# Hybrid SSM and dilated-attention block with gated convolutional feed-forward network

A Trainium2 kernel in Tile, and a series of changes to it. Each change is traced through the code, then its result is given.

The kernel runs an SSM phase, a dilated-attention phase, a gated mix, and then `ffn`, which holds the output projection, a convolutional up-projection with a Gelu gate, and a down-projection, with a layer norm after each residual. In the mix and `ffn`, each fp32 matmul operand is cut into a high and a low F32R half, mostly by `split`, and three matmuls per term accumulate in PSUM. Weights stream through `load_w` into the `ring` pool, with three slots each for the tags `raw`, `hi` and `lo`. The down-projection takes row tiles in groups (0, 1, 2), (3, 4, 5), (6, 7), accumulates over 22 values of `k` in eight one-slot PSUM pools `po`, and keeps the last five weights in `lw`. Dependencies on tiles and the release of slots order the engines.

## The inputs

The reference program's inputs, by name, type and shape:

~~~text
x: float32 [1, 1024, 1024]
positions: int32 [1, 1024]
w_in: float32 [1, 1024, 4864]
b_in: float32 [1, 4864]
ssm_lam_re: float32 [1, 2, 32, 64]
ssm_lam_im: float32 [1, 2, 32, 64]
ssm_log_dt: float32 [1, 2, 32]
ssm_b_re: float32 [1, 2, 32, 64, 16]
ssm_b_im: float32 [1, 2, 32, 64, 16]
ssm_c_re: float32 [1, 2, 32, 16, 64]
ssm_c_im: float32 [1, 2, 32, 16, 64]
ssm_d: float32 [1, 512]
w_glu_v: float32 [1, 512, 1024]
w_glu_g: float32 [1, 512, 1024]
w_attn_br: float32 [1, 256, 1024]
w_out: float32 [1, 1024, 1024]
ln1_g: float32 [1, 1024]
ln1_b: float32 [1, 1024]
w_up: float32 [1, 1024, 5632]
conv_w: float32 [1, 3, 5632]
conv_b: float32 [1, 5632]
w_down: float32 [1, 2816, 1024]
ln2_g: float32 [1, 1024]
ln2_b: float32 [1, 1024]
~~~

## The kernel

This version passes the check below. Parts that the changes do not touch are left out, as marked.

~~~python
import math
from contextlib import ExitStack
import numpy as np
import concourse.bass as bass
from concourse import mybir
F32 = mybir.dt.float32
F32R = mybir.dt.float32r
I32 = mybir.dt.int32
AF = mybir.ActivationFunctionType
ALU = mybir.AluOpType
PSUM = bass.MemoryType.PSUM
DRAM = bass.MemoryType.DRAM
P = 128
S = 1024
D = 1024
KT = 8
NG = 32
NST = 64
NCH = 16
SSMW = 512
HD = 64
NFF = 22
ALPHA = 2.0 ** 0.25
EPS = 1e-5
RMAGIC = 12582912.0
NEG = -1e30
TCK = {"schedule_with_timeline_sim": True}
DILS = (1, 4, 16)
LAG = 3
GATES0 = 8
KEEP = 5
def _parts(value, bits, n):
    out, rest = [], value
    for _ in range(n - 1):
        e = math.floor(math.log2(abs(rest))) - bits + 1
        p = math.floor(rest / 2.0 ** e) * 2.0 ** e
        out.append(p)
        rest -= p
    out.append(float(np.float32(rest)))
    return out
PI_PARTS = _parts(math.pi, 8, 4)
TWO_PI_PARTS = [2.0 * p for p in PI_PARTS]
INV_PI = float(np.float32(1.0 / math.pi))
INV_2PI = float(np.float32(0.5 / math.pi))
TWO_PI_DN = float(np.nextafter(np.float32(2.0 * math.pi), np.float32(0)))
if TWO_PI_DN * 0.5 > math.pi:
    TWO_PI_DN = float(np.nextafter(np.float32(TWO_PI_DN), np.float32(0)))
PI_DN = float(np.nextafter(np.float32(math.pi), np.float32(0)))
_OUTS = [((S, D), "float32")]
# ... lines 50 to 67 left out
def prepare(inp):
# ... lines 69 to 77 left out
    def ftiles(m):
        n = m.shape[1] // P
        return c(m.reshape(-1, P, n, P).transpose(2, 1, 0, 3).reshape(n, P, -1))
# ... lines 81 to 89 left out
    o["lam"] = c(np.tile(np.concatenate(lam, axis=1), (2, 1)))
# ... lines 91 to 107 left out
class K:
    def __init__(self, tc, A, out, dbg=None):
        self.tc, self.nc, self.A, self.out, self.dbg = tc, tc.nc, A, out, dbg or {}
        self.pinned = False
    def pool(self, name, bufs, space=bass.MemoryType.SB, side=None):
        return self.tc.tile_pool(name=name, bufs=bufs, space=space, side=side, reuse_waits="tile")
    def tt(self, out, a, b, op, eng=None):
        (eng or self.nc.vector).tensor_tensor(out, a, b, op)
    def ts(self, out, a, s1, op0, s2=None, op1=None, eng=None):
        e = eng or self.nc.vector
        if op1 is None:
            e.tensor_scalar(out, a, s1, None, op0)
        else:
            e.tensor_scalar(out, a, s1, s2, op0, op1)
    def stt(self, out, a, s, b, op0, op1):
        self.nc.vector.scalar_tensor_tensor(out, a, s, b, op0, op1)
    def act(self, out, a, f, **kw):
        self.nc.scalar.activation(out, a, f, **kw)
    def split(self, raw, hi, lo, lo_eng):
        self.act(hi, raw, AF.Copy)
        lo_eng.tensor_tensor(lo, raw, hi.bitcast(F32), ALU.subtract)
    def load_w(self, src, eng=None, keep=None):
        nc, r = self.nc, self.ring
        raw = r.tile([P, 1024], F32, tag="raw", name="raw")
        nc.sync.dma_start(raw, src)
        if keep:
            self.n_kept = getattr(self, "n_kept", 0) + 1
        hi, lo = ((keep.tile([P, 1024], F32R, name=f"w{t}{self.n_kept}") if keep else r.tile([P, 1024], F32R, tag=t, name=f"w{t}"))
                  for t in ("hi", "lo"))
        self.split(raw, hi, lo, eng or nc.gpsimd)
        return hi, lo
    def mm(self, *args, **kw):
        self.pin(self.nc.tensor.matmul(*args, **kw))
    def transpose(self, out, a):
        self.pin(self.nc.tensor.transpose(out, a, self.ident))
    def pin(self, ins):
        if self.pinned:
            self.tc.keep_in_program_order(ins)
    def mm3_steps(self, ps, terms):
        n = len(terms)
        for i, (ah, al, bh, bl) in enumerate(terms):
            self.mm(ps, ah, bh, start=(i == 0), stop=False)
            yield
            self.mm(ps, ah, bl, start=False, stop=False)
            yield
            self.mm(ps, al, bh, start=False, stop=(i == n - 1))
            yield
    def mm3(self, ps, terms):
        for _ in self.mm3_steps(ps, terms):
            pass
    def rint(self, out, a):
        self.ts(out, a, RMAGIC, ALU.add, RMAGIC, ALU.subtract)
    def run(self, upto="all"):
        tc, nc, A = self.tc, self.nc, self.A
        with ExitStack() as ctx:
            cst = ctx.enter_context(self.pool("cst", 1))
            self.ring = ctx.enter_context(self.pool("ring", 3))
            dram = ctx.enter_context(tc.tile_pool(name="dram", bufs=1, space=DRAM))
            self.gd = [dram.tile([P, S], F32, name=f"gd{i}") for i in range(16)]
            self.qkd = [dram.tile([192, S], F32, name=f"qkd{i}") for i in range(12)]
            self.csd = [dram.tile([P, 256], F32, name=f"csd{i}") for i in range(3)]
            self.vd = [dram.tile([S, 256], F32, name=f"vd{i}") for i in range(3)]
            self.zd = [dram.tile([P, 1024], F32, name=f"zd{i}") for i in range(4)]
            self.hd = [dram.tile([P, D], F32, name=f"hd{i}") for i in range(8)]
            self.kd = [dram.tile([P, 240], F32, name=f"kd{i}") for i in range(8)]
            self.atd = [dram.tile([S, 264], F32, name=f"atd{i}") for i in range(2)]
            cbig = cst.tile([P, 320 + 3 * P], F32, name="cbig")
            self.csm = csm = cst.tile([P, 8], F32, name="csm")
# ... lines 176 to 183 left out
            with ExitStack() as cx:
# ... lines 185 to 188 left out
                for k in range(KT):
                    self.xh.append(xp.tile([P, S], F32R, name=f"xh{k}"))
                    self.xl.append(xp.tile([P, S], F32R, name=f"xl{k}"))
# ... lines 192 to 202 left out
                def gates():
                    for i in range(GATES0, 16):
                        yield from self.feature_steps(A["wg"][i], self.bg[:, i:i + 1], self.gd[i], i == 15)
                self.attention_phase(atp, gates(), (16 - GATES0) * 48)
            mp = right.enter_context(self.pool("mp", 1, side="right"))
            self.mh = mp.tile([P, KT, S], F32R, name="mh")
            self.ml = mp.tile([P, KT, S], F32R, name="ml")
# ... lines 210 to 212 left out
    def feature_tile(self, *args):
        for _ in self.feature_steps(*args):
            pass
    def feature_steps(self, src, bias, dst, last=False):
# ... lines 217 to 220 left out
        pss = [self.psg.tile([P, 512], F32, tag="a", name="psg") for _ in range(2)]
# ... lines 222 to 229 left out
        for h in range(2):
            c, ps = cols[h], pss[h]
            yield from steps[h]
            o = self.gsb.tile([P, 512], F32, tag="g", name="gout")
# ... lines 234 to 241 left out
    def v_tiles(self, gi):
# ... lines 243 to 245 left out
        for i in range(0, 8, 2):
            o = self.gsb.tile([P, 2, 256], F32, tag="g", name="vout")
            ps = self.psg.tile([P, 2, 256], F32, tag="a", name="psv")
# ... lines 249 to 254 left out
    def ssm_phase(self, cs, bp):
        tc, nc, A = self.tc, self.nc, self.A
        co = cs.enter_context(self.pool("co", 1))
        self.utm = co.tile([P, NG, 8, NCH], F32, name="utm")
        wts = {}
        with self.pool("xraw", 1) as xr:
            raws = []
            for q in range(2):
                rw = xr.tile([P, 1024], F32, name=f"rawu{q}")
                raws.append(rw)
                for a in range(4):
# ... lines 266 to 268 left out
                    rx = xr.tile([P, S], F32, name=f"rawx{kt}")
# ... lines 270 to 276 left out
            bud = co.tile([P, 2, SSMW], F32, name="bud")
            lam = co.tile([P, 2, 64], F32, name="lam")
            ldt = co.tile([P, 64], F32, name="ldt")
# ... lines 280 to 282 left out
            for q in range(2):
                hi = self.ring.tile([P, 1024], F32R, tag="hi", name="uhi")
                lo = self.ring.tile([P, 1024], F32R, tag="lo", name="ulo")
# ... lines 286 to 298 left out
        bqg = bp.tile([P, 28], F32, name="bqg")
        self.bq, self.bg = bqg[:, 0:12], bqg[:, 12:28]
        self.bv = bp.tile([P, 768], F32, name="bvt")
# ... lines 302 to 304 left out
        with self.pool("psu", 4, space=PSUM) as psu:
            def evac(s2, half, ps):
                c = slice(256 * half, 256 * half + 256)
                for j in range(2):
                    self.tt(self.utm[:, 16 * half:16 * half + 16, 2 * s2 + j], ps[:, j].rearrange("p (g c) -> p g c", c=NCH),
                            bub[:, c].rearrange("p (g c) -> p g c", c=NCH), ALU.add)
            def lhs(t, kt, s):
                return t[kt][:, 7 - s::8]
            ps = [psu.tile([P, 2, 256], F32, tag="u", name=f"psu{i}") for i in range(4)]
# ... lines 314 to 326 left out
            for s2 in range(4):
                pt = psu.tile([P, 2, 256], F32, tag="u", name="psu_b")
# ... lines 329 to 341 left out
        for cb in range(4):
            z = self.late.tile([P, 8, P], F32, tag="z", name="z", bufs=1)
# ... lines 344 to 347 left out
            for h in range(2):
                zt = self.late.tile([P, 4, P], F32, tag="zt", name="zt", bufs=1)
                pt = pst.tile([P, 4, P], F32, tag="t", name="psz")
# ... lines 351 to 354 left out
    def coefficients(self, co, lre, lim, ldt):
# ... lines 356 to 358 left out
        def t(shape=(P, 64), dt=F32):
            n_[0] += 1
            return self.tmp.tile(list(shape), dt, tag=f"c{n_[0]}", name=f"c{n_[0]}")
        self.tmpx = self.pool("ctmp", 1, side="right")
        self.tmp = self.tmpx.__enter__()
        def exp_parts(x0, lo, hi, need_e, need_m1):
            x, n, r, p, em = t(), t(), t(), t(), t()
            ts(x, x0, lo, ALU.max, hi, ALU.min)
# ... lines 367 to 406 left out
        self.rho = co.tile([P, 64], F32, name="rho")
# ... lines 408 to 460 left out
        self.fh = fh = co.tile([P, 64], F32, name="fh")
        self.fl = fl = co.tile([P, 64], F32, name="fl")
# ... lines 463 to 470 left out
        self.pk = [co.tile([P, 8, 64], F32, name=f"pk{i}") for i in range(2)]
        self.pq = [co.tile([P, 9, 64], F32, name=f"pq{i}") for i in range(2)]
# ... lines 473 to 513 left out
    def ssm_u8(self, b, blk, pst, dsk):
        nc = self.nc
        pt = pst.tile([P, 4, P], F32, tag="t", name="psu8")
        for g in range(4):
            nc.tensor.transpose(pt[:, g], self.utm[:, 4 * b + g].rearrange("p s c -> p (s c)"), self.ident)
        u8 = self.late.tile([P, 4, P], F32, tag="u8", name="u8")
        self.act(u8, pt, AF.Copy)
        du = self.late.tile([P, 4, 8, NCH], F32, tag="du", name="du")
        dv = dsk[:, 64 * b:64 * b + 64].rearrange("p (g c) -> p g c", g=4).unsqueeze(2).to_broadcast([P, 4, 8, NCH])
        nc.gpsimd.tensor_tensor(du, self.utm[:, 4 * b:4 * b + 4], dv, ALU.mult)
        return u8, du
    def ssm_block(self, b, blk, pst, pss, psy, u8, du, zv):
        nc, tt, ts = self.nc, self.tt, self.ts
        gp = nc.gpsimd
        up, dn = slice(0, 64), slice(64, 128)
        sgn = self.csm[:, 2:3]
        bc = blk.tile([P, 4, 2, 4, NCH], F32, tag="bc", name="bc")
        for h in range(2):
            nc.scalar.dma_start(bc[64 * h:64 * h + 64].rearrange("p a d g c -> p (a d g c)"), self.A["bc"][b])
        X, CA, XB = {}, {}, {}
        for d in range(2):
            c0 = 32 * d + 4 * b
            cols = slice(c0, c0 + 4)
            def outer(pw, vec, m, rev):
                v = pw[:, ::-1] if rev else pw
                v = v[:, 0:m, cols].rearrange("p l g -> p g l").unsqueeze(3)
                w = bc[:, vec, d].unsqueeze(2)
                return v.to_broadcast([P, 4, m, NCH]), w.to_broadcast([P, 4, m, NCH])
            for which, m, pw, v1, v2 in ((0, 8, self.pk, 0, 1), (1, 9, self.pq, 2, 3)):
                o = (self.late if which else blk).tile([P, 4, m, NCH], F32, tag=f"X{which}{d}", name=f"X{which}{d}", bufs=1 + which)
                q = blk.tile([P, 4, 9, NCH], F32, tag="Xq", name="Xq", bufs=1)[:, :, 0:m]
# ... lines 545 to 554 left out
            xb = blk.tile([P, 4, 2, NCH], F32, tag=f"XB{d}", name=f"XB{d}", bufs=1)
# ... lines 556 to 558 left out
        pk = pst.tile([P, 4, P], F32, tag="t", name="psk")
# ... lines 560 to 564 left out
        kp = blk.tile([P, 240], F32, tag="kp", name="kp", bufs=1)
# ... lines 566 to 569 left out
        M = self.late.tile([P, 4, P], F32, tag="M", name="M")
# ... lines 571 to 574 left out
        for d in range(2):
            pt = pst.tile([P, 4, P], F32, tag="t", name="pst")
            for g in range(4):
                nc.tensor.transpose(pt[:, g], X[d][:, g].rearrange("p a c -> p (a c)"), self.ident)
            win[d] = blk.tile([P, 4, P], F32, tag=f"win{d}", name=f"win{d}", bufs=1)
            self.act(win[d], pt, AF.Copy)
        st = {}
        for d in range(2):
            c0 = 32 * d + 4 * b
            k8 = self.k8.unsqueeze(1).to_broadcast([P, 4, P])
            fh = self.fh[:, c0:c0 + 4].unsqueeze(2).to_broadcast([P, 4, P])
            fl = self.fl[:, c0:c0 + 4].unsqueeze(2).to_broadcast([P, 4, P])
            th = blk.tile([P, 4, P], F32, tag="th", name="th", bufs=1)
            t2 = blk.tile([P, 4, P], F32, tag="t2", name="t2", bufs=1)
            SS = blk.tile([P, 4, P], F32, tag="SS", name="SS")
# ... lines 590 to 597 left out
            CC = blk.tile([P, 4, P], F32, tag="CC", name="CC")
# ... lines 599 to 601 left out
            ps = pss.tile([P, 4, P], F32, tag="s", name="pss")
            for g in range(4):
                nc.tensor.matmul(ps[:, g], win[d][:, g], u8[:, g], start=True, stop=True)
            w1 = blk.tile([P, 4, P], F32, tag="w1", name="w1")
            w2 = blk.tile([P, 4, P], F32, tag="w2", name="w2")
# ... lines 607 to 611 left out
            for g in range(4):
                rho = self.rho[:, c0 + g:c0 + g + 1].to_broadcast([P, P])
                v = slice(None, None, -1) if d else slice(None)
                nc.vector.tensor_tensor_scan(w[:, g, v], rho, w1[:, g, v], 0.0, ALU.mult, ALU.add)
            tt(w2[up], w[dn], SS[dn], ALU.mult)
            tt(w2[dn], w[up], SS[up], ALU.mult)
            (nc.vector if b == 7 else gp).tensor_tensor(w1, w1, CC, ALU.mult)
            sr = self.late.tile([P, 4, P + 2], F32, tag=f"sr{d}", name=f"sr{d}", bufs=1)
# ... lines 620 to 623 left out
        py = psy.tile([P, 4, P], F32, tag="y", name="psy")
# ... lines 625 to 632 left out
    def attention_phase(self, atp, filler, n_filler):
        tc, nc, A, tt = self.tc, self.nc, self.A, self.tt
        gp = nc.gpsimd
        self.at = atp.tile([P, 2, S], F32, name="at")
        with ExitStack() as cx:
            ac = cx.enter_context(self.pool("ac", 1))
            rp = cx.enter_context(self.pool("rp", 6))
            qp = cx.enter_context(self.pool("qp", 2))
            wk = cx.enter_context(self.pool("awk", 2))
            w3 = cx.enter_context(self.pool("aw3", 3))
            pss = cx.enter_context(self.pool("psS", 2, space=PSUM))
            psp = cx.enter_context(self.pool("psP", 2, space=PSUM))
            pso = cx.enter_context(self.pool("psO", 2, space=PSUM))
            COS = ac.tile([P, S], F32, name="cos")
            SIN = ac.tile([P, S], F32, name="sin")
# ... lines 648 to 651 left out
            def prepare_group(gi):
                d = min(DILS[gi], 8)
                ns = S // d
                roped = {}
                for which, off in (("k", 6), ("q", 0)):
                    ro = qp.tile([P, 2, S], F32, tag=which, name=which)
                    for pr in range(2):
                        src = self.qkd[off + 2 * gi + pr]
                        src = src.rearrange("(h r) t -> h r t", h=2)
                        for z in range(2):
                            c = slice(512 * z, 512 * z + 512)
                            qb = rp.tile([P, 512], F32, tag="qb", name="qb")
                            nc.sync.dma_start(qb, src[:, 0:64, c])
                            qs = rp.tile([P, 512], F32, tag="qb", name="qs")
# ... lines 666 to 672 left out
                vt = qp.tile([P, 9, 256], F32, tag="v", name="v")
# ... lines 674 to 688 left out
            for t in range(n_units + 5):
                if t < n_units:
                    gi, i, u = 2 - t // 16, t % 16 // 2, t % 2
                    if t % 16 == 6 and gi > 0:
                        with tc.issue_after(self.rope_load):
                            groups[gi - 1] = prepare_group(gi - 1)
                    if u == 0:
                        st = w3.tile([P, 264], F32, tag="st", name="st")
                        po = pso.tile([P, 4, HD], F32, tag="o", name="pso")
                    parts[t] = self.attend(gi, i, u, groups[gi], st, po, wk, w3, pss, psp)
                for b in (t, t - 1, t - 2, t - 4):
                    if b in parts and next(parts[b], "end") == "end":
                        del parts[b]
                while done < (t + 1) * n_filler // (n_units + 4) and next(filler, "end") != "end":
                    done += 1
            for _ in filler:
                pass
            self.pinned = False
    def attend(self, gi, i, u, group, st, po, wk, w3, pss, psp):
# ... lines 708 to 711 left out
        if d == 1:
            lo, hi = max(0, q0 - 64), min(S, q0 + 192)
            m0 = 64 + lo - (q0 - 64)
            mask = self.band[:, m0:m0 + hi - lo]
            chunks = [(0, 64, 0), (64, 128, 1)] if i == 0 else [(0, 128, i), (128, 64 if i == 7 else 128, i + 1)]
        elif d == 4:
            r0 = q0 - q0 % ns
            if q0 == r0:
                lo, hi = r0, r0 + 192
                mask = self.band[:, 128:320]
                chunks = [(0, 128, i), (128, 64, i + 1)]
            else:
                lo, hi = r0, r0 + 256
                mask = self.band[:, 0:256]
                chunks = [(0, 128, i - 1), (128, 128, i)]
        else:
            lo, hi = q0, q0 + 128
            mask = self.diag
            chunks = [(0, 128, i)]
        n = hi - lo
        r = slice(64 * u, 64 * u + 64)
        ps = pss.tile([P, 2, 256], F32, tag="S", name="psS")
        for e in range(2):
            self.mm(ps[:, e, 0:n], q[r, e, q0:q0 + P], k[r, e, lo:hi], start=True, stop=True,
                             skip_group_check=True)
        sm = wk.tile([P, 2, 256], F32, tag="sm", name="sm", bufs=3)
        nm = w3.tile([P, 2], F32, tag="nm", name="nm")
# ... lines 739 to 748 left out
        pp = psp.tile([P, 2, 2, P], F32, tag="p", name="psp")
        pt = w3.tile([P, 2, 2, P], F32, tag="pt", name="pt")
        for e in range(2):
            for ci, (c0, cn, _) in enumerate(chunks):
                self.transpose(pp[0:cn, ci, e], sm[:, e, c0:c0 + cn])
        ranges = ([(slice(0, len(chunks)), chunks[0][1])] if len({cn for _, cn, _ in chunks}) == 1 else
                  [(slice(ci, ci + 1), cn) for ci, (_, cn, _) in enumerate(chunks)])
        for cs, cn in ranges:
            if u == 0:
# ... lines 758 to 761 left out
        for e in range(2):
            h = u + 2 * e
            for ci, (c0, cn, vi) in enumerate(chunks):
                self.mm(po[:, h], pt[0:cn, ci, e], vt[0:cn, vi, HD * h:HD * h + HD],
                                 start=(ci == 0), stop=(ci == len(chunks) - 1), skip_group_check=True)
        if u == 0:
            return
        if d != 1:
            self.act(st[:, 0:256], po.rearrange("p h e -> p (h e)"), AF.Copy)
            dst = self.atd[gi - 1]
            if d == 4:
# ... lines 773 to 777 left out
        else:
            acc = self.combine(i, st, po, wk, w3)
            yield
            self.attention_out(i, acc, psp)
    def combine(self, i, st, po, wk, w3):
        nc, tt = self.nc, self.tt
        scale = HD ** -0.5
        og = wk.tile([P, 2, 264], F32, tag="og", name="og", bufs=1)
        for g in range(2):
            nc.sync.dma_start(og[:, g], self.atd[g][P * i:P * i + P, :])
        mx = w3.tile([P, 4], F32, tag="mx", name="mx")
        tt(mx, st[:, 256:260], og[:, 0, 256:260], ALU.max)
        tt(mx, mx, og[:, 1, 256:260], ALU.max)
        e = w3.tile([P, 3, 4], F32, tag="e", name="e")
        dn = w3.tile([P, 3, 4], F32, tag="dn", name="dn")
# ... lines 793 to 803 left out
        acc = wk.tile([P, 4, HD], F32, tag="acc", name="acc", bufs=1)
        t2 = wk.tile([P, 4, HD], F32, tag="acc2", name="acc2", bufs=1)
        def w(g):
            return e[:, g].unsqueeze(2).to_broadcast([P, 4, HD])
        tt(acc, po, w(0), ALU.mult)
        for g in (1, 2):
            tt(t2, src[g][:, 0:256].rearrange("p (h e) -> p h e", h=4), w(g), ALU.mult)
            tt(acc, acc, t2, ALU.add)
        return acc
    def attention_out(self, i, acc, psp):
        ps = psp.tile([P, 512], F32, tag="p", name="psat")
        for j in range(2):
            self.transpose(ps[:, P * j:P * j + P], acc[:, 2 * j:2 * j + 2].rearrange("p h e -> p (h e)"))
        c = slice(P * i, P * i + P)
        v = ps[:, 0:256].rearrange("p (j t) -> p j t", j=2)
        self.act(self.at[:, :, c], v, AF.Copy)
    def layer_norm(self, r, g, b, wk, done, cols=(slice(0, 512), slice(512, 1024))):
        nc = self.nc
        st = wk.tile([P, 4, 6], F32, tag="bst", name="bst")
        n = len(cols)
        for h, c in enumerate(cols):
            nc.vector.bn_stats(st[:, h], r[:, c])
        mv = wk.tile([P, 2], F32, tag="mv", name="mv")
        nc.vector.bn_aggr(mv, st[:, 0:n])
        sd = wk.tile([P, 1], F32, tag="sd", name="sd")
        self.act(sd, mv[:, 1:2], AF.Sqrt, bias=self.csm[:, 5:6])
        nc.vector.reciprocal(sd, sd)
        for h in range(2):
            c = slice(512 * h, 512 * h + 512)
            self.stt(r[:, c], r[:, c], mv[:, 0:1], g[:, c], ALU.subtract, ALU.mult)
            self.stt(r[:, c], r[:, c], sd, b[:, c], ALU.mult, ALU.add)
            done(h, c)
    def mix_phase(self):
        nc, A, tt = self.nc, self.A, self.tt
        with ExitStack() as cx:
# ... lines 839 to 841 left out
            zp = cx.enter_context(self.pool("zp", 2))
            wk = cx.enter_context(self.pool("gwk", 2))
            pa = cx.enter_context(self.pool("pa", 3, space=PSUM, side="right"))
            zh, zl = [], []
            for cb in range(4):
                zh.append(zt.tile([P, S], F32R, name=f"zh{cb}"))
                zl.append(zt.tile([P, S], F32R, name=f"zl{cb}"))
            ath = zt.tile([P, 2, S], F32R, name="ath")
            atl = zt.tile([P, 2, S], F32R, name="atl")
            first = self.load_w(A["wglu"][0])
            zi = []
            for cb in range(4):
                zi.append((zp if cb % 2 == 0 else self.ring).tile([P, S], F32, tag="zi" if cb % 2 == 0 else "raw", name="zi"))
                nc.sync.dma_start(zi[cb], self.zd[cb])
            for h in range(2):
                for cb in range(4):
# ... lines 858 to 861 left out
                    else:
                        self.act(a, v, AF.Copy)
                    tt(b, v, a.bitcast(F32), ALU.subtract, nc.gpsimd if cb % 2 else None)
            sp, ab = {}, {}
            def glu(j):
                wh, wl = first if j == 0 else self.load_w(A["wglu"][j])
                wh, wl = (t.rearrange("p (k f) -> p k f", k=8) for t in (wh, wl))
                for h in range(2):
                    c = slice(512 * h, 512 * h + 512)
                    sg = wk.tile([P, 512], F32, tag="sg", name="sg", bufs=3)
                    nc.sync.dma_start(sg, self.gd[j][:, c])
                    self.act(sg, sg, AF.Sigmoid)
                    ps = {}
                    for m in (1, 0):
                        ps[m] = self.psg.tile([P, 512], F32, tag="a", name=f"psv{m}")
                        self.mm3(ps[m], [(wh[:, 4 * m + k], wl[:, 4 * m + k], zh[k][:, c], zl[k][:, c]) for k in range(4)])
                    gg = wk.tile([P, 512], F32, tag="gg", name="gg")
                    self.act(gg, ps[1], AF.Sigmoid)
                    tt(gg, ps[0], gg, ALU.mult)
                    sp[j, h] = spp.tile([P, 512], F32, tag="sp", name="sp")
                    nc.gpsimd.tensor_tensor(sp[j, h], gg, sg, ALU.mult)
            def mix(j):
                if j % 4 == 0:
                    raw = self.ring.tile([P, 1024], F32, tag="raw", name="abr")
                    nc.sync.dma_start(raw, A["wab"][j // 4])
                    ah = abp.tile([P, 4, 2, P], F32R, name="abh")
                    al = abp.tile([P, 4, 2, P], F32R, name="abl")
                    self.split(raw, ah.rearrange("p a b f -> p (a b f)"), al.rearrange("p a b f -> p (a b f)"), nc.gpsimd)
                    ab[0] = ah, al
                if j == 0:
                    for h in range(2):
                        c = slice(512 * h, 512 * h + 512)
                        self.split(self.at[:, :, c], ath[:, :, c], atl[:, :, c], nc.vector)
                ah, al = ab[0]
                for h in range(2):
                    c = slice(512 * h, 512 * h + 512)
                    ga = wk.tile([P, 512], F32, tag="ga", name="ga", bufs=3)
                    nc.sync.dma_start(ga, self.gd[8 + j][:, c])
                    self.act(ga, ga, AF.Sigmoid)
                    pb = pa.tile([P, 512], F32, tag="a", name="psab")
                    self.mm3(pb, [(ah[:, j % 4, k], al[:, j % 4, k], ath[:, k, c], atl[:, k, c]) for k in range(2)])
                    tt(ga, pb, ga, ALU.mult)
                    nc.gpsimd.tensor_tensor(ga, ga, sp[j, h], ALU.add)
                    self.split(ga, self.mh[:, j, c], self.ml[:, j, c], nc.vector)
            for j in range(KT + LAG):
                if j < KT:
                    glu(j)
                if j >= LAG:
                    mix(j - LAG)
    def ffn(self, right):
        tc, nc, A, tt = self.tc, self.nc, self.A, self.tt
        mh, ml = self.mh, self.ml
        with ExitStack() as ch:
            chh = ExitStack()
            hp = chh.enter_context(self.pool("hp", 1))
            hh = hp.tile([P, KT, S], F32R, name="hh")
            hl = hp.tile([P, KT, S], F32R, name="hl")
            with ExitStack() as cx:
                wk = cx.enter_context(self.pool("owk", 4))
                lw = cx.enter_context(self.pool("lw", 1))
                pt = cx.enter_context(self.pool("ptr", 2, space=PSUM))
                po = [cx.enter_context(self.pool(f"po{z}", 1, space=PSUM)) for z in range(6)]
                bank = {0: 0, 1: 2, 2: 4, 3: 0, 4: 2, 5: 4, 6: 0, 7: 2}
                gb = lw.tile([P, 2, D], F32, name="lngb")
                for z in range(2):
                    nc.sync.dma_start(gb[:, z], A["ln"][z:z + 1].partition_broadcast(P))
                for tiles in ((0, 1, 2), (3, 4, 5), (6, 7)):
                    halves = [slice(0, 512), slice(512, 1024)]
                    ps = {(i, c.start): po[bank[i] + n].tile([P, 512], F32, tag="o", name="pso") for i in tiles for n, c in enumerate(halves)}
                    w = {}
                    for k, i in self.order(KT, tiles):
                        if k not in w:
                            w[k] = self.load_w(A["wo"][k], nc.vector if k % 4 == 3 else None)
                        self.mm_rows(ps, i, k, KT, mh[:, k, P * i:P * i + P], ml[:, k, P * i:P * i + P], w[k], halves)
                    for i in tiles:
                        r = wk.tile([P, D], F32, tag="r", name="r")
                        nc.sync.dma_start(r, A["x"][P * i:P * i + P, :])
                        for c in halves:
                            self.stt(r[:, c], r[:, c], ALPHA, ps[i, c.start], ALU.mult, ALU.add)
                        def transposed(q, c):
                            nc.sync.dma_start(self.hd[i][:, c], r[:, c])
                            tr = pt.tile([P, 4, P], F32, tag="t", name="ptr")
                            for j in range(4):
                                k = 4 * q + j
                                nc.tensor.transpose(tr[:, j], r[:, P * k:P * k + P], self.ident)
                            v = [m[:, 4 * q:4 * q + 4, P * i:P * i + P] for m in (hh, hl)]
                            self.act(v[0], tr, AF.Copy)
                            tt(v[1], tr, v[0].bitcast(F32), ALU.subtract)
                        self.layer_norm(r, gb[:, 0], gb[:, 1], wk, transposed)
            right.close()
            gp_ = ch.enter_context(self.pool("gpool", 1, side="right"))
            G = gp_.tile([P, NFF, S], F32, name="G")
            with ExitStack() as cu:
                wk = cu.enter_context(self.pool("uwk", 2))
                cwp = cu.enter_context(self.pool("cwp", 1))
                pu = [cu.enter_context(self.pool(f"pu{z}", 1, space=PSUM)) for z in range(4)]
                cw = cwp.tile([P, NFF * 8], F32, name="cwt")
                nc.scalar.dma_start(cw, A["cw"])
                for j in range(NFF):
                    ws, ps, cv = [], [], []
                    for m in range(2):
                        wh, wl = self.load_w(A["wup"][j, m])
                        ws.append([t.rearrange("p (k f) -> p k f", k=KT) for t in (wh, wl)])
                        ps.append(pu[(3, 1, 2, 0)[(2 * j + m) % 4]].tile([P, S], F32, tag="u", name="psup"))
                    for h in range(2):
                        c = slice(512 * h, 512 * h + 512)
                        for m in range(2):
                            wh, wl = ws[m]
                            self.mm3(ps[m][:, c], [(wh[:, k], wl[:, k], hh[:, k, c], hl[:, k, c]) for k in range(KT)])
                    for m in range(2):
                        w0 = 8 * j + 4 * m
                        y = wk.tile([P, S], F32, tag=f"cv{m}", name="cv")
                        self.act(y, ps[m], AF.Identity, scale=cw[:, w0 + 1:w0 + 2], bias=cw[:, w0 + 3:w0 + 4])
                        self.stt(y[:, 1:S], ps[m][:, 0:S - 1], cw[:, w0:w0 + 1], y[:, 1:S], ALU.mult, ALU.add)
                        self.stt(y[:, 0:S - 1], ps[m][:, 1:S], cw[:, w0 + 2:w0 + 3], y[:, 0:S - 1], ALU.mult, ALU.add)
                        cv.append(y)
                    self.act(cv[0], cv[0], AF.Gelu)
                    tt(G[:, j], cv[0], cv[1], ALU.mult)
            chh.close()
            with ExitStack() as cd:
                wk = cd.enter_context(self.pool("dwk", 2))
                lw = cd.enter_context(self.pool("lw2", 1))
                po = [cd.enter_context(self.pool(f"po{z}", 1, space=PSUM)) for z in range(8)]
                gb = lw.tile([P, 2, D], F32, name="lngb2")
                for z in range(2):
                    nc.sync.dma_start(gb[:, z], A["ln"][2 + z:3 + z].partition_broadcast(P))
                bank = {0: 6, 1: 2, 2: 4, 3: 0, 4: 6, 5: 2, 6: 4, 7: 0}
                kept = {}
                for tiles in ((0, 1, 2), (3, 4, 5), (6, 7)):
                    cut = {i: (0, 512, 768, 1024) if i == 7 else (0, 512, 1024) for i in tiles}
                    cut = {i: [slice(c0, c1) for c0, c1 in zip(z, z[1:])] for i, z in cut.items()}
                    banks = {i: (0, 1, 6) if i == 7 else (bank[i], bank[i] + 1) for i in tiles}
                    ps = {(i, c.start): po[n].tile([P, 512], F32, tag="o", name="pso2")[:, 0:c.stop - c.start]
                          for i in tiles for c, n in zip(cut[i], banks[i])}
                    wd = P * len(tiles)
                    t0 = P * tiles[0]
                    w, wts = {}, {}
                    def operands(k):
                        if k in w:
                            return w[k]
                        for z in range(k, 3 if k == 0 else k + 1):
                            if z in wts:
                                continue
                            if z < NFF - KEEP:
                                wts[z] = self.load_w(A["wd"][z], nc.vector if len(tiles) == 2 and z % 3 == 2 else None)
                            else:
                                if z not in kept:
                                    kept[z] = self.load_w(A["wd"][z], None, lw)
                                wts[z] = kept[z]
                        if k == 0 and t0 == 0:
                            g0 = self.ring.tile([P, 2, 384], F32R, tag="raw", name="g0")
                            a, b = g0[:, 0], g0[:, 1]
                        else:
                            a = wk.tile([P, 384], F32R, tag="ghi", name="ghi", bufs=KEEP + 1)
                            b = wk.tile([P, 384], F32R, tag="glo", name="glo", bufs=KEEP + 1)
                        self.split(G[:, k, t0:t0 + wd], a[:, 0:wd], b[:, 0:wd], nc.vector)
                        w[k] = wts[k], a, b
                        return w[k]
                    def rows(i, k, cols=None):
                        wk_, a, b = operands(k)
                        c = slice(P * (i - tiles[0]), P * (i - tiles[0]) + P)
                        self.mm_rows(ps, i, k, NFF, a[:, c], b[:, c], wk_, cols or cut[i])
                    end = range(NFF - KEEP, NFF)
                    for k, i in self.order(NFF - KEEP, tiles, KEEP):
                        rows(i, k)
                    for i in tiles:
                        if i == 7:
                            for c in cut[i]:
                                for k in end:
                                    rows(i, k, (c,))
                        else:
                            for k in end:
                                rows(i, k)
                        r = wk.tile([P, D], F32, tag="r2", name="r2")
                        nc.sync.dma_start(r, self.hd[i])
                        for c in cut[i]:
                            self.stt(r[:, c], r[:, c], ALPHA, ps[i, c.start], ALU.mult, ALU.add)
                        def store(h, c):
                            nc.sync.dma_start(self.out[P * i:P * i + P, c], r[:, c])
                        self.layer_norm(r, gb[:, 0], gb[:, 1], wk, store, cut[i])
    @staticmethod
    def order(n, tiles, after=0):
        for k0 in range(0, n, 2):
            ks = range(k0, min(k0 + 2, n))
            if k0 == 0 or (k0 + 2 >= n and not after):
                yield from ((k, i) for i in tiles for k in ks)
            else:
                yield from ((k, i) for k in ks for i in tiles)
    def mm_rows(self, ps, i, k, n, ah, al, w, cols):
        mm = self.nc.tensor.matmul
        for c in cols:
            o = ps[i, c.start]
            mm(o, ah, w[0][:, c], start=(k == 0), stop=False, skip_group_check=True)
            mm(o, ah, w[1][:, c], start=False, stop=False, skip_group_check=True)
            mm(o, al, w[0][:, c], start=False, stop=(k == n - 1), skip_group_check=True)
def kernel(**inputs):
    import concourse.bacc as bacc
# ... lines 1059 to 1062 left out
    A = {n: nc.dram_tensor(n, a.shape, mybir.dt.from_np(a.dtype), kind="ExternalInput").ap() for n, a in arrays.items()}
    shape, dtype = _OUTS[0]
    out = nc.dram_tensor("out_0_dram", shape, mybir.dt.from_np(np.dtype(dtype)), kind="ExternalOutput").ap()
# ... lines 1066 to 1070 left out
~~~

## The check

Each version is built for the chip and then run in the instruction-level simulator with its race detector on. The run must end, and the outputs must be finite and agree with the reference within bounds. A version can fail by a data race (a PSUM bank conflict among them), a semaphore race, a deadlock, NaN or inf, wrong values, a read of memory that it has not written, or a refusal by the build. The simulator fills memory that was never written with NaN and refuses most reads of bytes that still belong to an earlier tile. Tile gives a tile its slot at its first write; tiles of one tag take their slots in the order in which the code first writes them, while other ready work may be reordered; a deadlock over slots is found when the kernel is built.

## Change 1, to the kernel above

~~~diff
--- before.py
+++ after.py
@@ -985,12 +985,12 @@
                 gb = lw.tile([P, 2, D], F32, name="lngb2")
                 for z in range(2):
                     nc.sync.dma_start(gb[:, z], A["ln"][2 + z:3 + z].partition_broadcast(P))
-                bank = {0: 6, 1: 2, 2: 4, 3: 0, 4: 6, 5: 2, 6: 4, 7: 0}
+                bank = {0: 0, 1: 6, 2: 2, 3: 4, 4: 0, 5: 6, 6: 2, 7: 4}
                 kept = {}
                 for tiles in ((0, 1, 2), (3, 4, 5), (6, 7)):
                     cut = {i: (0, 512, 768, 1024) if i == 7 else (0, 512, 1024) for i in tiles}
                     cut = {i: [slice(c0, c1) for c0, c1 in zip(z, z[1:])] for i, z in cut.items()}
-                    banks = {i: (0, 1, 6) if i == 7 else (bank[i], bank[i] + 1) for i in tiles}
+                    banks = {i: (4, 5, 0) if i == 7 else (bank[i], bank[i] + 1) for i in tiles}
                     ps = {(i, c.start): po[n].tile([P, 512], F32, tag="o", name="pso2")[:, 0:c.stop - c.start]
                           for i in tiles for c, n in zip(cut[i], banks[i])}
                     wd = P * len(tiles)
@@ -999,7 +999,7 @@
                     def operands(k):
                         if k in w:
                             return w[k]
-                        for z in range(k, 3 if k == 0 else k + 1):
+                        for z in range(k, (3 if t0 else 2) if k == 0 else k + 1):
                             if z in wts:
                                 continue
                             if z < NFF - KEEP:
@@ -1009,8 +1009,8 @@
                                     kept[z] = self.load_w(A["wd"][z], None, lw)
                                 wts[z] = kept[z]
                         if k == 0 and t0 == 0:
-                            g0 = self.ring.tile([P, 2, 384], F32R, tag="raw", name="g0")
-                            a, b = g0[:, 0], g0[:, 1]
+                            a = self.ring.tile([P, 384], F32R, tag="hi", name="ghi0")
+                            b = self.ring.tile([P, 384], F32R, tag="lo", name="glo0")
                         else:
                             a = wk.tile([P, 384], F32R, tag="ghi", name="ghi", bufs=KEEP + 1)
                             b = wk.tile([P, 384], F32R, tag="glo", name="glo", bufs=KEEP + 1)
~~~

The change renumbers the `po` banks of the down-projection, loads two weight tiles instead of three at `k == 0` of the first group, and moves that group's first `G` halves from `raw` to the ring's `hi` and `lo`. Two things are to be checked: whether row tiles accumulating together have disjoint `po` banks, and whether `ghi0` and `glo0` get ring slots without waiting on their own matmuls.

Each `po[z]` pool has `bufs=1`, so it holds one accumulator until the `stt` calls that read it are done. With the new `bank`, group (0, 1, 2) takes pools 0-1, 6-7, 2-3; group (3, 4, 5) takes 4-5, 0-1, 6-7; group (6, 7) takes 2-3 and `(4, 5, 0)`. No index repeats inside a group. Tile 7 inherits its pools from tiles 3 and 4, whose matmuls need nothing of the last group. Its three pieces start in three separate banks, so no `start` disturbs another piece.

In the first group `t0` is 0, so `operands(0)` loads z = 0 and 1, which is two `hi` and two `lo` tiles. `ghi0` and `glo0` are the third of each tag, and the ring has three slots. For k = 1 the halves come from `dwk`. Weight 2 is the fourth `hi` tile; its slot comes from k = 0 or k = 1 matmuls, which read only tiles that already have slots. Groups with nonzero `t0` load three weights but keep all halves of `G` in `dwk`.

Verdict: it passes the check.

Result: the version passed the check.

## Change 2, to the kernel above

~~~diff
--- before.py
+++ after.py
@@ -926,18 +926,18 @@
                 for z in range(2):
                     nc.sync.dma_start(gb[:, z], A["ln"][z:z + 1].partition_broadcast(P))
                 for tiles in ((0, 1, 2), (3, 4, 5), (6, 7)):
-                    halves = [slice(0, 512), slice(512, 1024)]
-                    ps = {(i, c.start): po[bank[i] + n].tile([P, 512], F32, tag="o", name="pso") for i in tiles for n, c in enumerate(halves)}
+                    ps = {(i, n): po[bank[i] + n].tile([P, 512], F32, tag="o", name="pso") for i in tiles for n in range(2)}
                     w = {}
                     for k, i in self.order(KT, tiles):
                         if k not in w:
                             w[k] = self.load_w(A["wo"][k], nc.vector if k % 4 == 3 else None)
-                        self.mm_rows(ps, i, k, KT, mh[:, k, P * i:P * i + P], ml[:, k, P * i:P * i + P], w[k], halves)
+                        self.mm_rows(ps, i, k, KT, mh[:, k, P * i:P * i + P], ml[:, k, P * i:P * i + P], w[k])
                     for i in tiles:
                         r = wk.tile([P, D], F32, tag="r", name="r")
                         nc.sync.dma_start(r, A["x"][P * i:P * i + P, :])
-                        for c in halves:
-                            self.stt(r[:, c], r[:, c], ALPHA, ps[i, c.start], ALU.mult, ALU.add)
+                        for n in range(2):
+                            c = slice(512 * n, 512 * n + 512)
+                            self.stt(r[:, c], r[:, c], ALPHA, ps[i, n], ALU.mult, ALU.add)
                         def transposed(q, c):
                             nc.sync.dma_start(self.hd[i][:, c], r[:, c])
                             tr = pt.tile([P, 4, P], F32, tag="t", name="ptr")
@@ -985,21 +985,17 @@
                 gb = lw.tile([P, 2, D], F32, name="lngb2")
                 for z in range(2):
                     nc.sync.dma_start(gb[:, z], A["ln"][2 + z:3 + z].partition_broadcast(P))
-                bank = {0: 6, 1: 2, 2: 4, 3: 0, 4: 6, 5: 2, 6: 4, 7: 0}
+                bank = {0: 0, 1: 6, 2: 2, 3: 4, 4: 0, 5: 6, 6: 2, 7: 4}
                 kept = {}
                 for tiles in ((0, 1, 2), (3, 4, 5), (6, 7)):
-                    cut = {i: (0, 512, 768, 1024) if i == 7 else (0, 512, 1024) for i in tiles}
-                    cut = {i: [slice(c0, c1) for c0, c1 in zip(z, z[1:])] for i, z in cut.items()}
-                    banks = {i: (0, 1, 6) if i == 7 else (bank[i], bank[i] + 1) for i in tiles}
-                    ps = {(i, c.start): po[n].tile([P, 512], F32, tag="o", name="pso2")[:, 0:c.stop - c.start]
-                          for i in tiles for c, n in zip(cut[i], banks[i])}
+                    ps = {(i, n): po[bank[i] + n].tile([P, 512], F32, tag="o", name="pso2") for i in tiles for n in range(2)}
                     wd = P * len(tiles)
                     t0 = P * tiles[0]
                     w, wts = {}, {}
                     def operands(k):
                         if k in w:
                             return w[k]
-                        for z in range(k, 3 if k == 0 else k + 1):
+                        for z in range(k, min(k + 3, NFF)):
                             if z in wts:
                                 continue
                             if z < NFF - KEEP:
@@ -1017,16 +1013,18 @@
                         self.split(G[:, k, t0:t0 + wd], a[:, 0:wd], b[:, 0:wd], nc.vector)
                         w[k] = wts[k], a, b
                         return w[k]
-                    def rows(i, k, cols=None):
+                    def rows(i, k, cols=(slice(0, 512), slice(512, 1024))):
                         wk_, a, b = operands(k)
                         c = slice(P * (i - tiles[0]), P * (i - tiles[0]) + P)
-                        self.mm_rows(ps, i, k, NFF, a[:, c], b[:, c], wk_, cols or cut[i])
+                        self.mm_rows(ps, i, k, NFF, a[:, c], b[:, c], wk_, cols)
                     end = range(NFF - KEEP, NFF)
                     for k, i in self.order(NFF - KEEP, tiles, KEEP):
                         rows(i, k)
                     for i in tiles:
+                        cut = (0, 512, 768, 1024) if i == 7 else (0, 512, 1024)
+                        cols = [slice(c0, c1) for c0, c1 in zip(cut, cut[1:])]
                         if i == 7:
-                            for c in cut[i]:
+                            for c in cols:
                                 for k in end:
                                     rows(i, k, (c,))
                         else:
@@ -1034,11 +1032,11 @@
                                 rows(i, k)
                         r = wk.tile([P, D], F32, tag="r2", name="r2")
                         nc.sync.dma_start(r, self.hd[i])
-                        for c in cut[i]:
-                            self.stt(r[:, c], r[:, c], ALPHA, ps[i, c.start], ALU.mult, ALU.add)
+                        for c in cols:
+                            self.stt(r[:, c], r[:, c], ALPHA, ps[i, c.start // 512][:, c.start % 512:(c.stop - 1) % 512 + 1], ALU.mult, ALU.add)
                         def store(h, c):
                             nc.sync.dma_start(self.out[P * i:P * i + P, c], r[:, c])
-                        self.layer_norm(r, gb[:, 0], gb[:, 1], wk, store, cut[i])
+                        self.layer_norm(r, gb[:, 0], gb[:, 1], wk, store, cols)
     @staticmethod
     def order(n, tiles, after=0):
         for k0 in range(0, n, 2):
@@ -1047,10 +1045,10 @@
                 yield from ((k, i) for i in tiles for k in ks)
             else:
                 yield from ((k, i) for k in ks for i in tiles)
-    def mm_rows(self, ps, i, k, n, ah, al, w, cols):
+    def mm_rows(self, ps, i, k, n, ah, al, w, cols=(slice(0, 512), slice(512, 1024))):
         mm = self.nc.tensor.matmul
         for c in cols:
-            o = ps[i, c.start]
+            o = ps[i, c.start // 512][:, c.start % 512:(c.stop - 1) % 512 + 1]
             mm(o, ah, w[0][:, c], start=(k == 0), stop=False, skip_group_check=True)
             mm(o, ah, w[1][:, c], start=False, stop=False, skip_group_check=True)
             mm(o, al, w[0][:, c], start=False, stop=(k == n - 1), skip_group_check=True)
~~~

The change keys PSUM tiles by half, slices row tile 7's second half inside one bank, renumbers the down-projection banks, and makes `operands` load up to two weights past every `k`. Two things are to be checked: whether each look-ahead `hi`/`lo` tile gets a ring slot without blocking matmuls that must free it, and whether tile 7's two column pieces accumulate and are read correctly in their shared bank.

`operands(0)` loads z = 0, 1, 2, which fills three `hi` and three `lo` slots; `g0` is the fourth `raw` tile and takes the slot that the split of weight 0 empties. `operands(1)` loads z = 3, whose `hi` and `lo` need weight 0's slots. Those are freed by the k = 0 matmuls, which read weight 0 and the k = 0 halves, never weight 3. The k = 1 halves sit in `dwk`, so ready work passes the waiting load. From k = 2, weight k + 2 needs the slot of weight k - 1, whose readers all stand earlier in the code; z of 17 and above goes to `lw`.

Tile 7 runs k = 0 to 16 over full halves, so `start=True` covers all 512 columns of `ps[7, 1]` once. For k = 17 to 21 the pieces are columns 0:256 and 256:512 with `start=False`, so both add. The Trainium skill's PSUM page says the last-matmul flag has no observable effect on hardware, and these matmuls pass `skip_group_check=True`, so the first piece's `stop` is harmless. The `stt` reads use the same slices and follow every matmul on that bank. The new `bank` gives no pool twice inside a group.

Verdict: it passes the check.

Result: the version passed the check.

## Change 3, to the kernel above

~~~diff
--- before.py
+++ after.py
@@ -1009,8 +1009,8 @@
                                     kept[z] = self.load_w(A["wd"][z], None, lw)
                                 wts[z] = kept[z]
                         if k == 0 and t0 == 0:
-                            g0 = self.ring.tile([P, 2, 384], F32R, tag="raw", name="g0")
-                            a, b = g0[:, 0], g0[:, 1]
+                            a = self.ring.tile([P, 384], F32R, tag="hi", name="ghi0")
+                            b = self.ring.tile([P, 384], F32R, tag="lo", name="glo0")
                         else:
                             a = wk.tile([P, 384], F32R, tag="ghi", name="ghi", bufs=KEEP + 1)
                             b = wk.tile([P, 384], F32R, tag="glo", name="glo", bufs=KEEP + 1)
~~~

The change places the first group's `k == 0` halves of `G` in the ring's `hi` and `lo` tags as `ghi0` and `glo0`, instead of one `raw` tile `g0`. Two things are to be checked: whether `ghi0` and `glo0` can get slots after the weight loads `operands(0)` makes first, and whether later `load_w` calls find `hi` and `lo` slots released in write order.

`for z in range(k, 3 if k == 0 else k + 1)` makes `operands(0)` load z = 0, 1 and 2 first, and each `load_w` writes one `hi` and one `lo` tile. The ring has three slots per tag, so all are taken. `ghi0` is the fourth `hi` tile, first written by `self.act(hi, raw, AF.Copy)` in `split`.

Weight 0 is released only after the k = 0 matmuls of row tiles 0, 1 and 2. Each of them takes `ah` or `al`, which are `ghi0` and `glo0`, so none can run before `ghi0` is written. Weights 1 and 2 are read by matmuls with `start=False` on the same accumulators, and these follow the k = 0 `start` on each bank. Thus `ghi0` waits for a `hi` slot, all three slots wait for matmuls, and every one of those waits for `ghi0`.

The next `load_w`, for z = 3, writes its `hi` after `ghi0` in the tag's order, so it adds no release. Zero of three slots ever come free, and the build finds a deadlock.

Verdict: it deadlocks.

Result: the version deadlocked.

~~~text
DeadlockException: Deadlock detected!
Tile r2_11438 (needed by I-11439, InstDMACopy from kernel.py::1036) is waiting for a slot of tag 'r2' (without tag= or offset=, a tile's tag is its name) of pool 'dwk' (bufs=2); all of that tag's slots are held by r2_11342, r2_11390.
Tile ghi0_10804 (needed by I-10806, InstActivation from kernel.py::125) is waiting for a slot of tag 'hi' of pool 'ring' (bufs=3); all of that tag's slots are held by whi_10788, whi_10794, whi_10800.
Tile ghi_10988 (needed by I-10990, InstActivation from kernel.py::125) is waiting for a slot of tag 'ghi' (without tag= or offset=, a tile's tag is its name) of pool 'dwk' (bufs=6); all of that tag's slots are held by ghi_10814, ghi_10848, ghi_10876, ghi_10904, ghi_10932, ghi_10960.
[cut]
~~~

## Change 4, on top of change 2

~~~diff
--- before.py
+++ after.py
@@ -1005,8 +1005,8 @@
                                     kept[z] = self.load_w(A["wd"][z], None, lw)
                                 wts[z] = kept[z]
                         if k == 0 and t0 == 0:
-                            g0 = self.ring.tile([P, 2, 384], F32R, tag="raw", name="g0")
-                            a, b = g0[:, 0], g0[:, 1]
+                            a = self.ring.tile([P, 384], F32R, tag="hi", name="ghi0")
+                            b = self.ring.tile([P, 384], F32R, tag="lo", name="glo0")
                         else:
                             a = wk.tile([P, 384], F32R, tag="ghi", name="ghi", bufs=KEEP + 1)
                             b = wk.tile([P, 384], F32R, tag="glo", name="glo", bufs=KEEP + 1)
~~~

The change stores the first group's `k == 0` halves of `G` in two ring tiles, `ghi0` under `hi` and `glo0` under `lo`, rather than in `g0` under `raw`. Two things are to be checked: whether every matmul reading `ghi0` and `glo0` still sees both halves whole, and whether the three `hi`/`lo` slots suffice for the weights loaded by `operands(0)` plus these tiles.

`a` and `b` are both [P, 384], and `wd` is 384 in the first group, so `split` writes `a[:, 0:wd]` and `b[:, 0:wd]` in full. `rows` reads columns `P * (i - tiles[0])` onward, 128 per row tile, so tiles 0, 1 and 2 cover 0 to 384. The contents and indices are right once both tiles are written.

`range(k, min(k + 3, NFF))` at k = 0 gives z = 0, 1, 2. Their `load_w` calls run ahead of the new tiles in the code and take three `hi` and three `lo` slots of a ring with three. `ghi0` is the fourth `hi`, so one weight must be released before `split` can write it.

Weight 0 is freed by the k = 0 matmuls of three row tiles, and all of those read `ghi0` or `glo0`. Weights 1 and 2 are freed by k = 1 and k = 2 matmuls, which accumulate with `start=False` behind k = 0 in the same banks. So `ghi0` needs a weight's slot, and every weight needs `ghi0`: four tiles for three slots, a deadlock.

Verdict: it deadlocks.

Result: the version deadlocked.

~~~text
DeadlockException: Deadlock detected!
Tile r2_11438 (needed by I-11439, InstDMACopy from kernel.py::1034) is waiting for a slot of tag 'r2' (without tag= or offset=, a tile's tag is its name) of pool 'dwk' (bufs=2); all of that tag's slots are held by r2_11342, r2_11390.
Tile ghi0_10804 (needed by I-10806, InstActivation from kernel.py::125) is waiting for a slot of tag 'hi' of pool 'ring' (bufs=3); all of that tag's slots are held by whi_10788, whi_10794, whi_10800.
Tile ghi_11000 (needed by I-11002, InstActivation from kernel.py::125) is waiting for a slot of tag 'ghi' (without tag= or offset=, a tile's tag is its name) of pool 'dwk' (bufs=6); all of that tag's slots are held by ghi_10820, ghi_10860, ghi_10888, ghi_10916, ghi_10944, ghi_10972.
[cut]
~~~

## Change 5, on top of change 2

~~~diff
--- before.py
+++ after.py
@@ -991,32 +991,29 @@
                     ps = {(i, n): po[bank[i] + n].tile([P, 512], F32, tag="o", name="pso2") for i in tiles for n in range(2)}
                     wd = P * len(tiles)
                     t0 = P * tiles[0]
-                    w, wts = {}, {}
+                    w = {}
                     def operands(k):
                         if k in w:
                             return w[k]
-                        for z in range(k, min(k + 3, NFF)):
-                            if z in wts:
-                                continue
-                            if z < NFF - KEEP:
-                                wts[z] = self.load_w(A["wd"][z], nc.vector if len(tiles) == 2 and z % 3 == 2 else None)
-                            else:
-                                if z not in kept:
-                                    kept[z] = self.load_w(A["wd"][z], None, lw)
-                                wts[z] = kept[z]
+                        if k < NFF - KEEP:
+                            wts = self.load_w(A["wd"][k], nc.vector if len(tiles) == 2 and k % 3 == 2 else None)
+                        else:
+                            if k not in kept:
+                                kept[k] = self.load_w(A["wd"][k], None, lw)
+                            wts = kept[k]
                         if k == 0 and t0 == 0:
-                            g0 = self.ring.tile([P, 2, 384], F32R, tag="raw", name="g0")
-                            a, b = g0[:, 0], g0[:, 1]
+                            a = self.ring.tile([P, 384], F32R, tag="hi", name="ghi0")
+                            b = self.ring.tile([P, 384], F32R, tag="lo", name="glo0")
                         else:
                             a = wk.tile([P, 384], F32R, tag="ghi", name="ghi", bufs=KEEP + 1)
                             b = wk.tile([P, 384], F32R, tag="glo", name="glo", bufs=KEEP + 1)
                         self.split(G[:, k, t0:t0 + wd], a[:, 0:wd], b[:, 0:wd], nc.vector)
-                        w[k] = wts[k], a, b
+                        w[k] = wts, a, b
                         return w[k]
                     def rows(i, k, cols=(slice(0, 512), slice(512, 1024))):
-                        wk_, a, b = operands(k)
+                        wts, a, b = operands(k)
                         c = slice(P * (i - tiles[0]), P * (i - tiles[0]) + P)
-                        self.mm_rows(ps, i, k, NFF, a[:, c], b[:, c], wk_, cols)
+                        self.mm_rows(ps, i, k, NFF, a[:, c], b[:, c], wts, cols)
                     end = range(NFF - KEEP, NFF)
                     for k, i in self.order(NFF - KEEP, tiles, KEEP):
                         rows(i, k)
~~~

The change drops the weight look-ahead, so `operands(k)` loads only weight `k`, and puts the first group's `k == 0` halves of `G` in the ring's `hi` and `lo` tags. Two things are to be checked: whether the weights and `ghi0`/`glo0` live together in the opening pair of `order` fit three slots per tag, and whether `w` and `kept` return each `k`'s own weight tiles.

`order` opens the first group with (0, 0), (1, 0), (0, 1), (1, 1), (0, 2), (1, 2) as (k, i). `operands(0)` writes weight 0 and then `ghi0`, two `hi` tiles; `operands(1)` writes weight 1, the third, and puts its halves in `dwk`. The `lo` tag counts the same. All six steps therefore run with three of three slots held. Weight 2 is the fourth `hi` tile, and its slot comes from k = 0 or k = 1 matmuls, whose operands are all placed. In later groups the ring's `hi` and `lo` hold weights only, and from k = 3 weight k needs the slot of weight k - 3, whose readers stand earlier in the code.

`w` is made anew for each group, and `w[k] = wts, a, b` stores the tuple that the same call loaded, so a later row tile gets that k back. For k of 17 and above, `kept[k]` is filled once, under names numbered by `n_kept`, so the five pairs in `lw` have separate tags and stay live. `rows` hands `wts` to `mm_rows`, where `w[0]` is the high half and `w[1]` the low one.

Verdict: it passes the check.

Result: the version passed the check.

## Change 6, to the kernel above

~~~diff
--- before.py
+++ after.py
@@ -990,7 +990,7 @@
                 for tiles in ((0, 1, 2), (3, 4, 5), (6, 7)):
                     cut = {i: (0, 512, 768, 1024) if i == 7 else (0, 512, 1024) for i in tiles}
                     cut = {i: [slice(c0, c1) for c0, c1 in zip(z, z[1:])] for i, z in cut.items()}
-                    banks = {i: (0, 1, 6) if i == 7 else (bank[i], bank[i] + 1) for i in tiles}
+                    banks = {i: (4, 5, 0) if i == 7 else (bank[i], bank[i] + 1) for i in tiles}
                     ps = {(i, c.start): po[n].tile([P, 512], F32, tag="o", name="pso2")[:, 0:c.stop - c.start]
                           for i in tiles for c, n in zip(cut[i], banks[i])}
                     wd = P * len(tiles)
~~~

The change moves the three accumulators of row tile 7 in the down-projection from `po` banks 0, 1 and 6 to banks 4, 5 and 0, leaving the `bank` table as it was. Two things are to be checked: whether bank 0 is released by its earlier row tile before tile 7 first writes it, and whether tiles 6 and 7, accumulated in one group, can both hold their banks.

`bank[3]` is 0, so pools 0 and 1 belong to tile 3 in group (3, 4, 5). Its `stt` reads end their use, and nothing in them depends on group (6, 7). Pool 0 therefore comes free for tile 7's last piece.

`bank[6]` is still 4, so tile 6 takes pools 4 and 5, and tile 7 is now given `(4, 5, 0)`. Each pool has `bufs=1`. `order` yields (0, 6), (1, 6), (0, 7), (1, 7) as (k, i), so tile 6 writes pools 4 and 5 first. The k = 0 matmuls of tile 7 on its first two pieces must wait until the `stt` of tile 6 has read both pools, which comes after tile 6's k = 21.

Tile 6 cannot get that far. `operands(0)` loaded weights 0, 1 and 2 into the three `hi` slots, and each also has tile 7 as a reader. Even with tile 6's matmuls moved ahead, its k = 3 needs weight 3, which needs a `hi` slot; those wait for tile 7, tile 7 waits for pools 4 and 5, and these wait for tile 6. The circle is closed.

Verdict: it deadlocks.

Result: the version deadlocked.

~~~text
DeadlockException: Deadlock detected!
Tile whi_12183 (needed by I-12185, InstActivation from kernel.py::125) is waiting for a slot of tag 'hi' of pool 'ring' (bufs=3); all of that tag's slots are held by whi_12108, whi_12114, whi_12120.
Tile raw_12256 (needed by I-12257, InstDMACopy from kernel.py::132) is waiting for a slot of tag 'raw' (without tag= or offset=, a tile's tag is its name) of pool 'ring' (bufs=3); all of that tag's slots are held by raw_12181, raw_12206, raw_12231.
Tile ghi_12262 (needed by I-12264, InstActivation from kernel.py::125) is waiting for a slot of tag 'ghi' (without tag= or offset=, a tile's tag is its name) of pool 'dwk' (bufs=6); all of that tag's slots are held by ghi_12124, ghi_12134, ghi_12162, ghi_12187, ghi_12212, ghi_12237.
[cut]
~~~
